# Two-layer model with gated recurrence, cross-attention, forgetting attention and squared-ReLU MLP

A Trainium2 kernel in Tile, and a series of changes to it. Each change is traced through the code, then its result is given.

The kernel handles 1024 tokens as two halves `h` of 512 columns, and each half passes through a recurrent mixer or forgetting attention, cross-attention and an MLP. Operands are split into a rounded part and a remainder, and `t3` turns each product into three TensorE matmuls, whose results VectorE and ScalarE take out of PSUM. The tags `pj`, `s`, `pt` and `o` have 2, 2, 3 and 1 PSUM buffers. Working tiles are allocated once, 58 in `self.R` and 25 in `self.F`, and handed out by first-in first-out `Slots` queues; the framework orders accesses to a tile as the code emits them, but nothing guards a Python name that still refers to a tile already returned. Generators and `weave` fix the order of emission, and weights are taken by `wnext` and `wpair` in the order in which `self.plan` lists them.

## The inputs

The reference program's inputs, by name, type and shape:

~~~text
x: float32 [1, 1024, 1024]
mem: float32 [1, 256, 1024]
norm_mix: float32 [2, 1024]
norm_mem: float32 [2, 1024]
w_mem_kv: float32 [2, 1024, 1024]
xa_q_gain: float32 [2, 128]
xa_k_gain: float32 [2, 128]
w_out: float32 [2, 1024, 1024]
norm_mlp: float32 [2, 1024]
w_mlp_in: float32 [2, 1024, 4096]
w_mlp_out: float32 [2, 4096, 1024]
w_in_a: float32 [1, 1024, 1536]
conv_w: float32 [1, 4, 512]
conv_b: float32 [1, 512]
w_rgate: float32 [1, 8, 64, 64]
b_rgate: float32 [1, 512]
w_igate: float32 [1, 8, 64, 64]
b_igate: float32 [1, 512]
lru_lambda: float32 [1, 512]
w_in_b: float32 [1, 1024, 2056]
b_forget: float32 [1, 8]
fox_q_gain: float32 [1, 64]
fox_k_gain: float32 [1, 64]
~~~

## The kernel

This version passes the check below. Parts that the changes do not touch are left out, as marked.

~~~python
import math
from collections import deque
from contextlib import ExitStack
import concourse.bass as bass
import concourse.tile as tile
from concourse import mybir
from concourse.masks import make_identity
from concourse._compat import with_exitstack
F32 = mybir.dt.float32
F32R = mybir.dt.float32r
I32 = mybir.dt.int32
AF = mybir.ActivationFunctionType
ALU = mybir.AluOpType
AX = mybir.AxisListType
PSUM = bass.MemoryType.PSUM
DRAM = bass.MemoryType.DRAM
P = 128
S = 1024
D = 1024
H = 512
KD = 8
M = 256
DFF = 4096
EPS = 1e-6
# ... lines 25 to 27 left out
MAGIC = 12582912.0
BIG = 3.0e38
GELU_C = math.sqrt(2.0 / math.pi)
PCOLS = {}
def _layout():
    n = 0
    for name, w in (
        ("gmix0", 8), ("gmix1", 8), ("gmem0", 8), ("gmem1", 8), ("gmlp0", 8), ("gmlp1", 8),
        ("xq0", 1), ("xq1", 1), ("xk0", 1), ("xk1", 1), ("conv", 16), ("convb", 4),
        ("br", 4), ("bi", 4), ("lam", 4), ("fq", 1), ("fk", 1), ("bf", 8),
    ):
        PCOLS[name] = (n, w)
        n += w
    return n
NPAR = _layout()
class Slots:
    def __init__(self, tiles):
        self.free_ = deque(tiles)
        self.low = len(tiles)
    def get(self):
        t = self.free_.popleft()
        self.low = min(self.low, len(self.free_))
        return t
    def put(self, *ts):
        for t in ts:
            self.free_.append(t)
def drain(g):
    for _ in g:
        pass
def advance(g, n=1):
    live = True
    for _ in range(n):
        if next(g, StopIteration) is StopIteration:
            live = False
            break
    return live
def weave(main, side, rate):
    acc = 0.0
    for _ in main:
        acc += rate
        k = int(acc)
        acc -= k
        advance(side, k)
def chain(*gs):
    for g in gs:
        yield from g
PRM = {
    "nz": 4,
    "xorder": 0,
    "in_a0": 0.3, "xq0": 0.7, "in_u1": 1.0,
    "in_g1": 1.0, "xq1": 1.0, "op0": 1.0, "op1": 0.3,
    "fp00": 1.0, "mid": 1.2, "fp10": 0.8, "fp11": 1.0, "opx": 0.8, "opl": 0.5,
    "cp_xa0": 0, "cp_xa1": 0, "cp_xb0": 0, "cp_xb1": 0, "cp_f00": 0, "cp_f01": 0, "cp_f10": 0, "cp_f11": 0,
    "cp_kv0": 0, "cp_kv1": 0,
    "pa": (1, 3), "pb0": (), "pb1": (), "pb2": (), "pm0": (), "pm1": (),
}
class Builder:
    NR = 58
    NF = 25
    FW = 515
    PB = {"pj": 2, "s": 2, "pt": 3, "o": 1}
    def __init__(self, ctx, tc, ins, out):
        self.tc, self.nc, self.ins, self.out = tc, tc.nc, ins, out
        nc = self.nc
        cst = ctx.enter_context(tc.tile_pool(name="cst", bufs=1))
        self.sm = ctx.enter_context(tc.tile_pool(name="sm", bufs=2))
        self.ps = ctx.enter_context(tc.tile_pool(name="ps", bufs=1, space=PSUM))
        self.dr = ctx.enter_context(tc.tile_pool(name="dr", bufs=1, space=DRAM))
        self.cst = cst
        self.R = Slots([cst.tile([P, 512], F32R, name=f"r{i}") for i in range(self.NR)])
        self.F = Slots([cst.tile([P, self.FW], F32, name=f"f{i}") for i in range(self.NF)])
        self.wraw = [cst.tile([P, 1056], F32, name=f"wr{i}") for i in range(2)]
        self.whi = [cst.tile([P, 1056], F32R, name=f"wh{i}") for i in range(3)]
        self.wlo = [cst.tile([P, 1056], F32R, name=f"wl{i}") for i in range(3)]
        self.par = cst.tile([P, NPAR], F32, name="par")
        nc.sync.dma_start(self.par, ins["par"])
        self.ident = cst.tile([P, P], F32, name="ident")
        make_identity(nc, self.ident)
        self.ones = cst.tile([P, P], F32, name="ones")
        nc.vector.memset(self.ones, 1.0)
        self.cD = cst.tile([P, 1], F32, name="cD")
        nc.vector.memset(self.cD, 1.0 / D)
        self.grp = None
        self.grp_prev, self.grp_cur = [], []
        self.plan = []
        self.wpos = self.wload = self.wrawn = 0
        self.rs_tok = [None, None]
# ... lines 115 to 117 left out
        self.uid = 0
        self.pool_parts = PRM["pa"]
        self.done = set()
        self.hid = {}
# ... lines 122 to 127 left out
    def nm(self, s):
        self.uid += 1
        return f"{s}_{self.uid}"
    def pc(self, name, i=0, n=1):
        a = PCOLS[name][0] + i
        return self.par[:, a:a + n]
    def psum(self, tag):
        return self.ps.tile([P, 512], F32, tag=tag, bufs=self.PB[tag], name=self.nm("ps" + tag))
    def small(self, n, tag, bufs=2):
        return self.sm.tile([P, n], F32, tag=tag, bufs=bufs, name=self.nm(tag))
    def after(self, later, earlier):
        self.tc.add_manual_dep(
            later.ins, earlier.ins.name,
            mybir.DependencyInfo(mybir.DependencyClass.NoSync, mybir.DependencyReason.DATA),
            reason="order")
    def tab(self, grp, *a, **k):
        i = self.nc.scalar.activation(*a, **k)
        if grp != self.grp:
            self.grp = grp
            self.grp_prev, self.grp_cur = self.grp_cur, []
            for p in self.grp_prev:
                self.after(i, p)
        else:
            self.after(i, self.grp_cur[0])
        self.grp_cur.append(i)
        return i
    def _wbuf(self, i, bufs):
        return bufs[i % len(bufs)][:, :self.plan[i][1]]
    def _wraw(self, upto):
        while self.wrawn < min(len(self.plan), upto):
            i = self.wrawn
            self.nc.sync.dma_start(self._wbuf(i, self.wraw), self.plan[i][0])
            self.wrawn += 1
    def _wsplit(self, upto):
        nc = self.nc
        while self.wload < min(len(self.plan), upto):
            i = self.wload
            self._wraw(i + 1)
            n = self.plan[i][1]
            parts = self.plan[i][2]
            raw, hi, lo = (self._wbuf(i, b) for b in (self.wraw, self.whi, self.wlo))
            for q in range(parts):
# ... lines 170 to 175 left out
    def wnext(self):
        i = self.wpos
        self.wpos += 1
        self._wsplit(i + 3)
        return self._wbuf(i, self.whi), self._wbuf(i, self.wlo)
    def wpair(self):
        i = self.wpos
        self.wpos += 2
        self._wsplit(i + 3)
        return [(self._wbuf(j, self.whi), self._wbuf(j, self.wlo)) for j in (i, i + 1)]
    def mm(self, out, terms):
        n = len(terms)
        for j, (a, b) in enumerate(terms):
            self.nc.tensor.matmul(out, lhsT=a, rhs=b, start=(j == 0), stop=(j == n - 1))
    def mmq(self, out, terms, q):
        n = len(terms)
        for j, (a, b) in enumerate(terms):
            self.nc.tensor.matmul(out, lhsT=a, rhs=b, start=(j == 0), stop=(j == n - 1))
            if (j + 1) % q == 0 and j + 1 < n:
                yield
    @staticmethod
    def t3(ah, al, bh, bl):
        return [(ah, bh), (ah, bl), (al, bh)]
    def rsqrt(self, v, n, tag):
        nc = self.nc
        y = self.small(n, tag)
        t = self.small(n, tag + "t")
        nc.vector.tensor_scalar(y.bitcast(I32), v.bitcast(I32), -0.5, float(0x5F3759DF), ALU.mult, ALU.add)
        for _ in range(3):
            nc.vector.tensor_tensor(t, y, y, ALU.mult)
            nc.vector.scalar_tensor_tensor(t, t, -0.5, v, ALU.mult, ALU.mult)
            nc.vector.scalar_tensor_tensor(y, t, 1.5, y, ALU.add, ALU.mult)
        return y
    def log1p_exp_negabs(self, z, n, tag):
        nc = self.nc
        V = nc.vector
# ... lines 212 to 237 left out
    def sqacc(self, k, h, xt, eng=None):
        nc = self.nc
        sq = self.F.get()
        nc.scalar.activation(sq[:, :H], xt, AF.Square)
        if k == 0:
            self.ss[h] = sq
        else:
            (eng or nc.gpsimd).tensor_tensor(self.ss[h][:, :H], self.ss[h][:, :H], sq[:, :H], ALU.add)
            self.F.put(sq)
    def split(self, xt, g, n=H):
        hi, lo = self.R.get(), self.R.get()
        self.nc.scalar.activation(hi[:, :n], xt, AF.Copy, scale=g)
        self.nc.vector.scalar_tensor_tensor(lo[:, :n], xt, g, hi[:, :n].bitcast(F32), ALU.mult, ALU.subtract)
        return hi, lo
    def split_sb(self, src, n=H):
        hi, lo = self.R.get(), self.R.get()
        self.nc.scalar.activation(hi[:, :n], src, AF.Copy)
        self.nc.vector.tensor_tensor(lo[:, :n], src, hi[:, :n].bitcast(F32), ALU.subtract)
        return hi, lo
    def norm_fin(self, h, bcast):
        drain(self.norm_fin_g(h, bcast))
    def norm_fin_g(self, h, bcast):
        nc = self.nc
        ss = self.ss[h]
        st = self.psum("o")
        for t in range(4):
            self.mm(st[:, t:t + 1], [(ss[:, t * P:(t + 1) * P], self.cD)])
        self.vx[h] = self.small(4, f"vx{h}")
        nc.vector.tensor_scalar(self.vx[h], st[:, :4], EPS, None, ALU.add)
        self.rs_tok[h] = self.rsqrt(self.vx[h], 4, f"rst{h}")
        self.F.put(ss)
        if bcast:
            yield
            dg = self.F.get()
            for t in range(4):
                nc.vector.tensor_scalar(dg[:, t * P:(t + 1) * P], self.ident, self.rs_tok[h][:, t:t + 1], None, ALU.mult)
            pb = self.psum("o")
            self.mm(pb, [(self.ones, dg[:, :H])])
            self.rsb[h] = dg
            nc.scalar.activation(dg[:, :H], pb, AF.Copy)
    def load_x(self, k, h, src):
        x = self.F.get()
        self.nc.sync.dma_start(x[:, :H], src[k, :, h * H:(h + 1) * H])
        return x
    def norm_split(self, h, g, src, stats):
        xs = self.xg[h] = []
        for k in range(8):
            x = self.load_x(k, h, src)
            if stats:
                self.sqacc(k, h, x[:, :H])
            xs.append(self.split(x[:, :H], self.pc(g, k)))
            self.F.put(x)
            yield
    def xg_free(self, h):
        for hi, lo in self.xg[h]:
            self.R.put(hi, lo)
    def tok_proj(self, xs, t, ws, n):
        ps = self.psum("pj")
        c = slice(t * P, (t + 1) * P)
        terms = []
        for k in range(8):
            wh, wl = ws[k // 4]
            s = slice((k % 4) * n, (k % 4 + 1) * n)
            terms += self.t3(xs[k][0][:, c], xs[k][1][:, c], wh[:, s], wl[:, s])
        yield from self.mmq(ps[:, :n], terms, 12)
        return ps
    def raw_stats(self, ps, raw, st, hd, dve):
        nc = self.nc
        if dve:
            nc.vector.tensor_copy(raw, ps[:, :M])
        else:
            nc.scalar.activation(raw, ps[:, :M], AF.Copy)
        sq = self.F.get()
        nc.scalar.activation(sq[:, :M], raw, AF.Square)
        nc.vector.reduce_sum(st, sq[:, :M].rearrange("p (a b) -> p a b", b=hd), AX.X)
        self.F.put(sq)
    def plan_kv(self, l, idx=range(8)):
        for c in idx:
            self.plan.append((self.ins["wkv"][l * 8 + c], 1024, 4))
    def kv(self, l):
# ... lines 318 to 324 left out
        for i in range(4):
            a, b = self.R.get(), self.R.get()
            rel += [a, b]
            for j in range(2):
# ... lines 329 to 332 left out
                xs.append((a[:, s], b[:, s]))
            sq = ss if i == 0 else self.F.get()
            nc.scalar.activation(sq[:, :H], raw[i][:, :H], AF.Square)
            if i:
                nc.gpsimd.tensor_tensor(ss[:, :H], ss[:, :H], sq[:, :H], ALU.add)
                self.F.put(sq)
        self.F.put(*raw)
# ... lines 340 to 345 left out
        for c in range(2):
            ws = self.wpair()
            for t in range(2):
                ps = yield from self.tok_proj(xs, t, ws, M)
                self.raw_stats(ps, kn[t][:, c * M:(c + 1) * M], kst[:, t * 4 + c * 2:t * 4 + c * 2 + 2], P, PRM[f"cp_kv{l}"])
                yield
        st = self.psum("o")
# ... lines 353 to 364 left out
        for t in range(2):
            v3 = kn[t][:, :H].rearrange("p (a b) -> p a b", b=P)
            nc.vector.tensor_tensor(v3, v3, rk[:, t * 4:(t + 1) * 4].unsqueeze(2).broadcast_to([P, 4, P]), ALU.mult)
        self.vM = [(self.R.get(), self.R.get()) for _ in range(2)]
        for c in range(2):
# ... lines 370 to 386 left out
            self.kT.append(kt)
        self.F.put(*kn)
    def kv_free(self):
        self.R.put(*self.kT)
        for a, b in self.vM:
            self.R.put(a, b)
    def xq_proj(self, h, l=0):
        nc = self.nc
        raw = [self.F.get() for _ in range(4)]
        st = self.small(16, "xst", 1)
        for c in range(2):
            ws = self.wpair()
            for t in range(4):
                ps = yield from self.tok_proj(self.xg[h], t, ws, M)
                self.raw_stats(ps, raw[t][:, c * M:(c + 1) * M], st[:, t * 4 + c * 2:t * 4 + c * 2 + 2], P, PRM[f"cp_x{'ab'[l]}{h}"])
                yield
        ve = self.small(4, "fve", 1)
        nc.vector.tensor_scalar(ve, self.vx[h], EPS, None, ALU.mult)
        for t in range(4):
            s4 = st[:, t * 4:(t + 1) * 4]
            nc.vector.tensor_scalar(s4, s4, 1.0 / 128, ve[:, t:t + 1], ALU.mult, ALU.add)
        r = self.rsqrt(st, 16, "xr")
        for t in range(4):
            v3 = raw[t][:, :H].rearrange("p (a b) -> p a b", b=P)
            nc.gpsimd.tensor_tensor(v3, v3, r[:, t * 4:(t + 1) * 4].unsqueeze(2).broadcast_to([P, 4, P]), ALU.mult)
        self.xraw = raw
    def xattn(self, h):
        nc = self.nc
        raw = self.xraw
        xqs = []
        for hd in range(4):
            pt = self.psum("pt")
            for t in range(4):
                nc.tensor.transpose(pt[:, t * P:(t + 1) * P], raw[t][:, hd * P:(hd + 1) * P], self.ident)
            xqs.append(self.split_sb(pt))
            yield
        self.F.put(*raw)
        pts = [[], []]
        def scores(pr):
            for t in range(4):
                sp = self.psum("s")
                for j in range(2):
                    qh, ql = xqs[2 * pr + j]
                    kt = self.kT[2 * pr + j]
                    c = slice(t * P, (t + 1) * P)
                    self.mm(sp[:, j * M:(j + 1) * M], self.t3(qh[:, c], ql[:, c], kt[:, :M], kt[:, M:]))
                nb = self.small(2, "xnb")
                nc.vector.reduce_max(nb, sp.rearrange("p (a b) -> p a b", b=M), AX.X)
                nc.vector.tensor_scalar(nb, nb, -1.0, None, ALU.mult)
# ... lines 436 to 442 left out
                for j in range(2):
                    nc.gpsimd.tensor_scalar(p[:, j * M:(j + 1) * M], p[:, j * M:(j + 1) * M], rc[:, j:j + 1], 0.0, ALU.mult, ALU.add)
                pts[pr].append(p)
                yield
# ... lines 447 to 449 left out
        def values(pr):
            pend = None
            o = None
            def pv(hd, mt, ph, pl, o):
                vh, vl = self.vM[mt]
                c = slice(hd * P, (hd + 1) * P)
                for q, (a, b) in enumerate(self.t3(vh[:, c], vl[:, c], ph, pl)):
                    nc.tensor.matmul(o, lhsT=a, rhs=b, start=(mt == 0 and q == 0), stop=(mt == 1 and q == 2))
                self.R.put(ph, pl)
                if mt == 1:
                    ys.append(self.split_sb(o))
            for j in range(2):
                hd = 2 * pr + j
                for mt in range(2):
# ... lines 464 to 466 left out
                    ph, pl = self.split_sb(pt)
                    if pend is not None:
                        pv(*pend)
                    if mt == 0:
# ... lines 471 to 477 left out
        a, b = scores(1), values(0)
        live = True
        while live:
            x1, x2 = advance(a), advance(b)
            live = x1 or x2
            yield
        yield from values(1)
    def plan_st(self, name, idx):
        for i in idx:
            self.plan.append((self.ins[name][i], 1024, 1))
    def plan_mv(self, name, idx=range(4)):
        for i in idx:
            self.plan.append((self.ins[name][i], 1024, 4))
    def proj_T(self, xs, tag="pj"):
        wh, wl = self.wnext()
        ps = self.psum(tag)
        terms = []
        for k in range(8):
            c = slice(k * P, (k + 1) * P)
            terms += self.t3(wh[:, c], wl[:, c], xs[k][0], xs[k][1])
        yield from self.mmq(ps, terms, 6)
        return ps
    def lru_init(self):
        nc = self.nc
        self.halo = [self.cst.tile([P, 3], F32, name=f"halo{m}") for m in range(4)]
        self.hsl = [self.cst.tile([P, 1], F32, name=f"hsl{m}") for m in range(4)]
        for m in range(4):
            nc.vector.memset(self.halo[m], 0.0)
    def lru_setup(self):
        nc = self.nc
        lam = self.pc("lam", 0, 4)
        L = self.log1p_exp_negabs(lam, 4, "spl")
# ... lines 510 to 512 left out
        self.sp4 = self.cst.tile([P, 4], F32, name="sp4")
        self.sp8 = self.cst.tile([P, 4], F32, name="sp8")
# ... lines 515 to 549 left out
    def lru_gate(self, h, m, ps):
        nc = self.nc
        g, t = self.F.get(), self.F.get()
        G, T = g[:, :H], t[:, :H]
        nc.vector.tensor_tensor(G, ps, self.rsb[h][:, :H], ALU.mult)
        nc.scalar.activation(T, G, AF.Square)
        nc.gpsimd.tensor_scalar(T, T, 0.044715, 1.0, ALU.mult, ALU.add)
        nc.gpsimd.tensor_tensor(T, T, G, ALU.mult)
        self.tab("e", T, T, AF.Tanh, scale=GELU_C)
        nc.vector.scalar_tensor_tensor(G, T, 1.0, G, ALU.add, ALU.mult)
        self.F.put(t)
        return g
    def lru_scan(self, h, ri):
        nc = self.nc
        V = nc.vector
# ... lines 565 to 586 left out
        for m in range(4):
            r, i = ri[m]
            inv = r0s[m]
            nc.gpsimd.tensor_tensor(r[:, n], r[:, n], inv[:, n], ALU.mult)
            V.tensor_tensor(i[:, n], i[:, n], r[:, n], ALU.mult)
            V.tensor_scalar(inv[:, n], inv[:, n], 2.0, -1.0, ALU.mult, ALU.add)
            V.tensor_tensor_scan(r[:, n], inv[:, n], i[:, n], 0.0 if h == 0 else self.hsl[m], ALU.mult, ALU.add)
            if h == 0:
                V.tensor_copy(self.hsl[m], r[:, 511:512])
# ... lines 596 to 599 left out
    def lru_out(self, h, gts):
        self.ymix[h] = []
        n = slice(0, H)
        for g, r in zip(gts, self.hs[h]):
            self.nc.vector.scalar_tensor_tensor(g[:, n], g[:, n], 0.5, r[:, n], ALU.mult, ALU.mult)
            self.ymix[h].append(self.split_sb(g[:, n]))
            self.F.put(g, r)
            yield
    def outproj(self, h, ks, src, dst, gain, last):
        nc = self.nc
        if last and gain is not None:
            self.xg[h] = []
            self.x[h] = []
        for m in range(8):
# ... lines 614 to 617 left out
            for i, k in enumerate(ks):
                c = slice(i * P, (i + 1) * P)
                terms += self.t3(wh[:, c], wl[:, c], *(self.ymix[h][k] if k < 4 else self.ymem[h][k - 4]))
            yield from self.mmq(ps, terms, 6)
            xv = x[:, :H]
            nc.vector.tensor_tensor(xv, xv, ps, ALU.add)
            if last:
                self.sqacc(m, h, xv, None if gain is None else nc.vector)
            if dst is not None:
                nc.sync.dma_start(dst[m, :, h * H:(h + 1) * H], xv)
            if last and gain is not None:
                self.xg[h].append(self.split(xv, self.pc(gain, m)))
                self.x[h].append(x)
            else:
                self.F.put(x)
            yield
        for k in ks:
            self.R.put(*(self.ymix[h][k] if k < 4 else self.ymem[h][k - 4]))
    def outproj2(self, h, k0, k1, src, gain, side):
        nc = self.nc
# ... lines 638 to 640 left out
        def terms(ks, ws):
            t = []
            for i, k in enumerate(ks):
                c = slice(i * P, (i + 1) * P)
                t += self.t3(ws[0][:, c], ws[1][:, c], *(self.ymix[h][k] if k < 4 else self.ymem[h][k - 4]))
            return t
        def part(ps, ks, first, last):
            ts = terms(ks, self.wnext())
            for j, (a, b) in enumerate(ts):
                nc.tensor.matmul(ps, lhsT=a, rhs=b, start=(first and j == 0), stop=(last and j == len(ts) - 1))
                if j == 5:
                    yield
        for m in range(n):
            pss.append(self.psum(tags[m]))
            yield from part(pss[m], k0, True, False)
            advance(side, 2)
            yield
        drain(side)
        self.xg[h] = []
        self.x[h] = []
        for m in range(8):
            x = self.load_x(m, h, src)
            if m == n:
                pss.append(self.psum("pj"))
                yield from part(pss[m], k0, True, False)
            yield from part(pss[m], k1, False, True)
            xv = x[:, :H]
            nc.vector.tensor_tensor(xv, xv, pss[m], ALU.add)
            self.sqacc(m, h, xv, nc.vector)
            self.xg[h].append(self.split(xv, self.pc(gain, m)))
            self.x[h].append(x)
            yield
        for k in k0 + k1:
            self.R.put(*(self.ymix[h][k] if k < 4 else self.ymem[h][k - 4]))
    def kv_gw_free(self):
        self.kv_free()
        for a, b in self.gw:
            self.R.put(a, b)
        yield
    def plan_mlp(self, l):
        w1 = [(self.ins["w1"][l * 32 + m], 1024, 1) for m in range(32)]
        w2 = [(self.ins["w2"][l * 32 + i], 1024, 1) for i in range(32)]
        self.plan += w1[0:4]
        for g in range(8):
            self.plan += w1[4 * (g + 1):4 * (g + 1) + 2]
            self.plan += w2[4 * g:4 * g + 4]
            self.plan += w1[4 * (g + 1) + 2:4 * (g + 2)]
    def mlp_z(self, m, hs, hook=None):
        nc = self.nc
        wh, wl = self.wnext()
        for h in hs:
            xs = self.xg[h]
            ps = self.psum("pj")
            terms = []
            for k in range(8):
                c = slice(k * P, (k + 1) * P)
                terms += self.t3(wh[:, c], wl[:, c], xs[k][0], xs[k][1])
            yield from self.mmq(ps, terms, 6)
            if hook is not None and h == 1:
                hook()
            r = self.F.get()
            n = slice(0, H)
            nc.vector.scalar_tensor_tensor(r[:, n], ps, 0.0, self.rsb[h][:, n], ALU.max, ALU.mult)
            hi, lo = self.R.get(), self.R.get()
            nc.scalar.activation(hi, r[:, n], AF.Square)
            nc.gpsimd.tensor_tensor(r[:, n], r[:, n], r[:, n], ALU.mult)
            nc.vector.tensor_tensor(lo, r[:, n], hi.bitcast(F32), ALU.subtract)
            self.F.put(r)
            self.hid[(m, h)] = (hi, lo)
            yield
    def mlp_early(self, nz):
        for m in range(nz):
            yield from self.mlp_z(m, (0,))
    def mlp(self, l, src, nz, nxt=None):
        nc = self.nc
        hid = self.hid
        for m in range(4):
            drain(self.mlp_z(m, (1,) if m < nz else (0, 1), (lambda: self.norm_fin(1, True)) if m == 0 else None))
        self.x[0] = [self.load_x(k, 0, src) for k in range(8)]
        for g in range(8):
            if g < 7:
                for m in range(4 * g + 4, 4 * g + 6):
                    drain(self.mlp_z(m, (0, 1)))
            else:
                for h in range(2):
                    self.xg_free(h)
                    self.F.put(self.rsb[h])
                if l == 0:
                    advance(nxt)
                    self.xg[0] = []
            for c in range(4):
                wh, wl = self.wnext()
                for d in range(2):
                    dm = 2 * c + d
                    for h in range(2):
                        ps = self.psum("pj")
                        terms = []
                        for kk in range(4):
                            s = slice(kk * M + d * P, kk * M + (d + 1) * P)
                            terms += self.t3(wh[:, s], wl[:, s], *hid[(4 * g + kk, h)])
                        self.mm(ps, terms)
                        x = self.x[h][dm][:, :H]
                        nc.vector.tensor_tensor(x, x, ps, ALU.add)
                        if g == 7:
                            if l == 0:
                                nc.sync.dma_start(self.xs[dm, :, h * H:(h + 1) * H], x)
                                self.sqacc(dm, h, x, nc.vector if h == 0 else None)
                                if h == 0:
                                    self.xg[0].append(self.split(x, self.pc("gmix1", dm)))
                            else:
                                nc.sync.dma_start(self.out[dm, :, h * H:(h + 1) * H], x)
                            self.F.put(self.x[h][dm])
            for m in range(4 * g, 4 * g + 4):
                for h in range(2):
                    self.R.put(*hid[(m, h)])
            if g < 7:
                for m in range(4 * g + 6, 4 * g + 8):
                    drain(self.mlp_z(m, (0, 1)))
    def fox_setup(self):
        nc = self.nc
        self.tri = self.cst.tile([P, P], F32, name="tri")
        nc.gpsimd.memset(self.tri, 1.0)
        nc.gpsimd.affine_select(out=self.tri, in_=self.tri, pattern=[[1, P]], base=0,
                                channel_multiplier=-1, compare_op=ALU.is_ge, fill=0.0)
        self.idr = self.cst.tile([P, P], F32R, name="idr")
        nc.scalar.activation(self.idr, self.ident, AF.Copy)
        self.msk = self.cst.tile([P, P], F32R, name="msk")
        t = self.F.get()
        nc.gpsimd.memset(t[:, :P], 0.0)
        nc.gpsimd.affine_select(out=t[:, :P], in_=t[:, :P], pattern=[[-1, P]], base=0,
                                channel_multiplier=1, compare_op=ALU.is_ge, fill=1.0e30)
        nc.scalar.activation(self.msk, t[:, :P], AF.Copy)
        self.F.put(t)
        self.gk8 = self.cst.tile([P, 1], F32, name="gk8")
        nc.vector.tensor_scalar(self.gk8, self.pc("fk"), -0.125, None, ALU.mult)
        self.cs = self.dr.tile([2, 32, P], F32, name="cscr")
        self.kscr = self.dr.tile([2, 8, 2, 64, H], F32, name="kscr")
        self.qscr = self.dr.tile([2, 8, 2, 64, H], F32, name="qscr")
        self.yscr = self.dr.tile([4, P, H], F32, name="yscr")
        self.carry = None
    def plan_fox(self, c):
        for w in ("wkb", "wqb"):
            self.plan_mv(w, (2 * c, 2 * c + 1))
        for kk in range(2):
            self.plan.append((self.ins[f"wvb{c}"][kk], 1024 if c else 1056, 4))
    def fox_proj(self, h, c):
        nc = self.nc
        xs = self.xg[h]
        rs = self.rs_tok[h]
        raw = [self.F.get() for _ in range(4)]
        st = self.small(32, "fst", 1)
        for w in range(2):
            ws = self.wpair()
            for t in range(4):
                ps = yield from self.tok_proj(xs, t, ws, M)
                self.raw_stats(ps, raw[t][:, w * M:(w + 1) * M], st[:, t * 8 + w * 4:t * 8 + w * 4 + 4], 64, PRM[f"cp_f{h}{c}"])
                yield
        ve = self.small(4, "fve", 1)
        nc.vector.tensor_scalar(ve, self.vx[h], EPS, None, ALU.mult)
        for t in range(4):
            s8 = st[:, t * 8:(t + 1) * 8]
            nc.vector.tensor_scalar(s8, s8, 1.0 / 64, ve[:, t:t + 1], ALU.mult, ALU.add)
        r = self.rsqrt(st, 32, "fr")
        for t in range(4):
            v3 = raw[t][:, :H].rearrange("p (a b) -> p a b", b=64)
            nc.vector.tensor_tensor(v3, v3, r[:, t * 8:(t + 1) * 8].unsqueeze(2).broadcast_to([P, 8, 64]), ALU.mult)
        def trans(i):
            pt = self.psum("pt")
            for t in range(4):
                nc.tensor.transpose(pt[:, t * P:(t + 1) * P], raw[t][:, i * P:(i + 1) * P], self.ident)
            hi, lo = self.split(pt, self.gk8 if i < 2 else self.pc("fq"))
            scr = self.kscr if i < 2 else self.qscr
            hd = 4 * c + 2 * (i % 2)
            for j, x in enumerate((hi, lo)):
                nc.sync.dma_start(scr[h, hd:hd + 2, j], x.bitcast(F32))
            self.R.put(hi, lo)
        if c == 0:
            fl = self.small(32, "fl", 1)
            fl3 = fl.rearrange("p (a t) -> p a t", t=4)
        ws = self.wpair()
        n = 256 if c else 264
        for t in range(4):
            ps = yield from self.tok_proj(xs, t, ws, n)
            v = self.R.get()
            v4 = v.rearrange("p (a b) -> p a b", b=P)
            src = ps[:, :M].rearrange("p (a b) -> p a b", b=64)
            nc.scalar.activation(v4[:, :, 0:64], src, AF.Copy, scale=rs[:, t:t + 1])
            nc.vector.scalar_tensor_tensor(v4[:, :, 64:128], src, rs[:, t:t + 1],
                                           v4[:, :, 0:64].bitcast(F32), ALU.mult, ALU.subtract)
            self.vst[(4 * h + t, c)] = v
# ... lines 831 to 839 left out
    def fox_decay(self, h, fl):
        nc = self.nc
        L = self.log1p_exp_negabs(fl, 32, "lf")
# ... lines 843 to 852 left out
        if h == 0:
            nc.vector.memset(pre3[:, :, 0], 0.0)
        else:
            nc.vector.tensor_copy(pre3[:, :, 0], self.carry)
        for t in range(4):
# ... lines 858 to 865 left out
        ct = self.sm.tile([32, P], F32, tag="ct", bufs=1, name=self.nm("ct"))
# ... lines 867 to 869 left out
    def fox_load(self, h, hd):
        nc = self.nc
        qs = []
        for j in range(2):
            q = self.R.get()
            nc.gpsimd.dma_start(q, self.qscr[h, hd, j:j + 1].broadcast_to([2, 64, H]))
            qs.append(q)
        ks = []
        for b in range(h + 1):
            k = self.R.get()
            nc.gpsimd.dma_start(k, self.kscr[b, hd].rearrange("a p t -> (a p) t"))
            ks.append(k)
        return qs, ks
    def fox_ck(self, h, hd):
        ck = []
        for b in range(h + 1):
            c = self.F.get()
            self.nc.sync.dma_start(c[:, :H], self.cs[b, hd * 4:(hd + 1) * 4].rearrange("a b -> (a b)").unsqueeze(0).broadcast_to([P, H]))
            ck.append(c)
        return ck
    def fox_scores(self, h, hd, qk, ps):
# ... lines 891 to 893 left out
        for i in range(4):
            row, mn = [], None
            for b in range(h + 1):
                n = H if b < h else (i + 1) * P
                sp = self.psum("s")
                c = slice(i * P, (i + 1) * P)
# ... lines 900 to 916 left out
            for s, n in row:
                nc.gpsimd.tensor_scalar(s[:, :n], s[:, :n], rc, 0.0, ALU.mult, ALU.add)
            ps.append([s for s, _ in row])
            yield
        self.R.put(*qs, *ks)
        self.F.put(*ck)
    def fox_pv(self, h, hd, ps):
# ... lines 924 to 926 left out
        def pv(j, c, ph, pl):
            v = self.vst[(j, hd // 4)][:, (hd % 4) * P:(hd % 4 + 1) * P]
            nc.tensor.matmul(o[:, c], lhsT=v, rhs=ph[:, c], start=(j == 0), stop=False)
            nc.tensor.matmul(o[:, c], lhsT=v, rhs=pl[:, c], start=False, stop=(j == nj - 1))
            self.R.put(ph, pl)
        pend = None
        for j in range(nj):
            b, jj = j // 4, j % 4
            lo_i = jj if b == h else 0
            pt = self.psum("pt")
            for i in range(lo_i, 4):
# ... lines 938 to 942 left out
            if jj == 3:
                self.F.put(*[row[b] for row in ps])
            if pend is not None:
                pv(*pend)
            pend = (j, c, ph, pl)
# ... lines 948 to 951 left out
        n = slice(0, H)
        a, b = (slice(0, 64), slice(64, 128)) if hd % 2 == 0 else (slice(64, 128), slice(0, 64))
        nc.scalar.activation(self.osum[a, n], o[b, :], AF.Copy)
        nc.vector.tensor_tensor(self.osum[a, n], self.osum[a, n], o[a, :], ALU.add)
        if hd % 2:
            if h == 0:
                nc.sync.dma_start(self.yscr[hd // 2], self.osum[:, n])
            else:
                self.ymix[h].append(self.split_sb(self.osum[:, n]))
            self.F.put(self.osum)
        yield
    def fox(self, h):
# ... lines 964 to 966 left out
        for hd in range(9):
            while hd < 8 and (h, hd // 4) not in self.done:
                yield
            if hd < 8:
                ps = []
                if qk is None:
                    qk = self.fox_load(h, hd)
                sc = self.fox_scores(h, hd, qk, ps)
                qk = None
            else:
                sc = iter(())
            pv = self.fox_pv(h, hd - 1, pend) if hd else iter(())
            live = True
            rows = 0
            while live:
                live = advance(sc)
                rows += 1
                for _ in range(1 + h):
                    live = advance(pv) or live
                yield
            pend = ps
    def run(self):
        self.xs = self.dr.tile([8, P, S], F32, name="xspill")
        nc = self.nc
        xT = self.ins["xT"]
        K_M, K_X, K_0, K_1 = [4, 5, 6, 7], [0, 1, 2, 3], [0, 1], [2, 3]
        self.plan_st("wina", range(4))
        for m in range(4):
            self.plan_kv(0, (2 * m, 2 * m + 1))
            self.plan_st("wina", (4 + m,))
        self.plan_mv("wxqa")
        self.plan_mv("wxqa")
        self.plan_st("wina", range(8))
        self.plan_st("wout0", range(8))
        w0 = self.ins["wout0"]
        self.plan += [(w0[m, :, 0:512], 512, 1) for m in range(7)]
        self.plan += [(w0[m, :, 512:1024], 512, 1) for m in range(7)]
        self.plan += [(w0[7, :, 0:512], 512, 1), (w0[7, :, 512:1024], 512, 1)]
        self.plan_mlp(0)
        self.plan_kv(1)
        self.plan_mv("wxqb")
        self.plan_fox(0)
        self.plan_fox(1)
        self.plan += [(self.ins["wout1m"][m], 512, 1) for m in range(8)]
        self.plan_mv("wxqb")
        self.plan_fox(0)
        self.plan_fox(1)
        self.plan += [(self.ins["wout1x"][m], 512, 1) for m in range(8)]
        self.plan += [(self.ins["wout1m"][m], 512, 1) for m in range(8)]
        self.plan += [(self.ins["w1"][32 + m], 1024, 1) for m in range(PRM["nz"])]
        self.plan += [(self.ins["wout1x"][m], 512, 1) for m in range(8)]
        self.plan_mlp(1)
        self._wraw(1)
        nrm = [self.norm_split(h, "gmix0", xT, True) for h in range(2)]
        advance(nrm[0], 4)
        self._wraw(2)
        drain(nrm[0])
        kv = self.kv(0)
        gts = [[], []]
        ris = [{}, {}]
        def in_a0():
            ucs = {}
            h = 0
            nf = self.norm_fin_g(h, True)
            ps = []
            self.lru_init()
            for m in range(4):
                ps.append((yield from self.proj_T(self.xg[h], "pj" if m < 2 else "s")))
                if m < 2:
                    advance(nf)
                    yield
                if m == 1:
                    for j in range(2):
                        ucs[j] = self.lru_u(h, j, ps[j])
                    self.lru_setup()
                    advance(kv)
                elif m > 1:
                    ucs[m] = self.lru_u(h, m, ps[m])
# ... lines 1045 to 1047 left out
            for m in range(4):
                for _ in range(4):
                    advance(kv)
                    yield
                ps = yield from self.proj_T(self.xg[h])
# ... lines 1053 to 1056 left out
            self.F.put(self.rsb[h])
            drain(kv)
        ucs1 = {}
        def in_u1():
            for m in range(4):
                ps = yield from self.proj_T(self.xg[1])
                ucs1[m] = self.lru_u(1, m, ps)
                yield
        def in_g1():
            for m in range(4):
                ps = yield from self.proj_T(self.xg[1])
                gts[1].append(self.lru_gate(1, m, ps))
                yield
            self.F.put(self.rsb[1])
        side = nrm[1]
        weave(in_a0(), side, PRM["in_a0"])
        drain(side)
        lru0 = chain(self.lru_scan(0, ris[0]), self.lru_out(0, gts[0]))
        weave(self.xq_proj(0), lru0, PRM["xq0"])
        drain(lru0)
        self.xg_free(0)
        self.norm_fin(1, True)
        xa0 = self.xattn(0)
        weave(self.xq_proj(1), xa0, PRM["xq1"])
        weave(in_u1(), xa0, PRM["in_u1"])
        drain(xa0)
        for m in range(4):
            ris[1][m] = self.lru_gates(1, m, ucs1[m])
        side = [self.xattn(1), self.lru_scan(1, ris[1])]
        side = chain(*side[::-1 if PRM["xorder"] else 1])
        weave(in_g1(), side, PRM["in_g1"])
        self.xg_free(1)
        side = chain(side, self.lru_out(1, gts[1]))
        weave(self.outproj(0, K_M + K_X, xT, self.xs, None, True), side, PRM["op0"])
        side = chain(side, self.kv_gw_free())
        ns = self.norm_split(0, "gmlp0", self.xs, False)
        self.norm_fin(0, True)
        weave(self.outproj2(1, K_M, K_X, xT, "gmlp0", side), ns, PRM["op1"])
        drain(ns)
        kv = self.kv(1)
        self.pool_parts = PRM["pm0"]
        self.mlp(0, self.xs, 0, kv)
        self.fox_setup()
        self.norm_fin(0, False)
        drain(kv)
        self.vst = {}
        drain(self.xq_proj(0, 1))
        self.norm_fin(1, False)
        xa = self.xattn(0)
        self.pool_parts = PRM["pb0"]
        weave(self.fox_proj(0, 0), xa, PRM["fp00"])
        drain(xa)
        fx = self.fox(0)
        opm = self.outproj(0, K_M, self.xs, self.xs, None, False)
# ... lines 1111 to 1128 left out
        def early():
            yield from self.outproj(0, K_X, self.xs, self.xs, None, True)
            self.norm_fin(0, True)
            ns = self.norm_split(0, "gmlp1", self.xs, False)
            op = self.outproj(1, K_M, self.xs, self.xs, None, False)
            for k, _ in enumerate(op):
                if k % 4 == 3:
                    advance(ns)
                yield
            drain(ns)
            yield from self.mlp_early(NZ)
        NZ = PRM["nz"]
# ... lines 1141 to 1148 left out
def kernel_body(ctx: ExitStack, tc: tile.TileContext, ins, out):
    Builder(ctx, tc, ins, out).run()
def _pack(inp):
    import numpy as np
    f = {k: np.ascontiguousarray(np.asarray(v)) for k, v in inp.items()}
    C = np.ascontiguousarray
    def st(w):
        k, n = w.shape
        return C(w.reshape(k // P, P, n // P, P).transpose(2, 1, 0, 3).reshape(n // P, P, k))
    def mv(w, width=256, kc=4):
        k, n = w.shape
        return C(w.reshape(k // (P * kc), kc, P, n // width, width).transpose(3, 0, 2, 1, 4)
                 .reshape(-1, P, kc * width))
# ... lines 1162 to 1191 left out
    def put(name, a):
        s, w = PCOLS[name]
        par[:, s:s + w] = a
    def cols(v):
        return v.reshape(-1, P).T
# ... lines 1197 to 1207 left out
    put("fq", np.tile(f["fox_q_gain"][0], 2)[:, None])
    put("fk", np.tile(f["fox_k_gain"][0], 2)[:, None])
# ... lines 1210 to 1212 left out
def kernel(**inputs):
# ... lines 1214 to 1219 left out
    for name, a in arrays.items():
        feed[f"in_{name}_dram"] = a
        args[name] = nc.dram_tensor(f"in_{name}_dram", a.shape, mybir.dt.from_np(a.dtype), kind="ExternalInput").ap()
    out = nc.dram_tensor("out_0_dram", (8, P, S), F32, kind="ExternalOutput").ap()
# ... lines 1224 to 1229 left out
~~~

## The check

Each version is built for the chip and then run in the instruction-level simulator with its race detector on. The run must end, and the outputs must be finite and agree with the reference within bounds. A version can fail by a data race (a PSUM bank conflict among them), a semaphore race, a deadlock, NaN or inf, wrong values, a read of memory that it has not written, or a refusal by the build. The simulator fills memory that was never written with NaN and refuses most reads of bytes that still belong to an earlier tile. Tile gives a tile its slot at its first write; tiles of one tag take their slots in the order in which the code first writes them, while other ready work may be reordered; a deadlock over slots is found when the kernel is built.

## Change 1, to the kernel above

~~~diff
--- before.py
+++ after.py
@@ -71,7 +71,12 @@
 def chain(*gs):
     for g in gs:
         yield from g
+CHOICE = {f"v3_{a}{b}": range(5) for a in range(2) for b in range(2)}
+CHOICE.update({f"x3_{a}{b}": range(5) for a in "ab" for b in range(2)})
+CHOICE["nz"] = range(5)
 PRM = {
+    "v3_00": 0, "v3_01": 0, "v3_10": 0, "v3_11": 0,
+    "x3_a0": 4, "x3_a1": 4, "x3_b0": 4, "x3_b1": 4,
     "nz": 4,
     "xorder": 0,
     "in_a0": 0.3, "xq0": 0.7, "in_u1": 1.0,
@@ -408,7 +413,7 @@
         r = self.rsqrt(st, 16, "xr")
         for t in range(4):
             v3 = raw[t][:, :H].rearrange("p (a b) -> p a b", b=P)
-            nc.gpsimd.tensor_tensor(v3, v3, r[:, t * 4:(t + 1) * 4].unsqueeze(2).broadcast_to([P, 4, P]), ALU.mult)
+            (nc.gpsimd if t < PRM[f"x3_{'ab'[l]}{h}"] else nc.vector).tensor_tensor(v3, v3, r[:, t * 4:(t + 1) * 4].unsqueeze(2).broadcast_to([P, 4, P]), ALU.mult)
         self.xraw = raw
     def xattn(self, h):
         nc = self.nc
@@ -677,10 +682,10 @@
         for a, b in self.gw:
             self.R.put(a, b)
         yield
-    def plan_mlp(self, l):
+    def plan_mlp(self, l, nz):
         w1 = [(self.ins["w1"][l * 32 + m], 1024, 1) for m in range(32)]
         w2 = [(self.ins["w2"][l * 32 + i], 1024, 1) for i in range(32)]
-        self.plan += w1[0:4]
+        self.plan += w1[nz:4] + (w1[0:4] if nz else [])
         for g in range(8):
             self.plan += w1[4 * (g + 1):4 * (g + 1) + 2]
             self.plan += w2[4 * g:4 * g + 4]
@@ -696,7 +701,7 @@
                 c = slice(k * P, (k + 1) * P)
                 terms += self.t3(wh[:, c], wl[:, c], xs[k][0], xs[k][1])
             yield from self.mmq(ps, terms, 6)
-            if hook is not None and h == 1:
+            if hook is not None:
                 hook()
             r = self.F.get()
             n = slice(0, H)
@@ -714,8 +719,16 @@
     def mlp(self, l, src, nz, nxt=None):
         nc = self.nc
         hid = self.hid
-        for m in range(4):
-            drain(self.mlp_z(m, (1,) if m < nz else (0, 1), (lambda: self.norm_fin(1, True)) if m == 0 else None))
+        nf = self.norm_fin_g(1, True)
+        step = lambda: advance(nf)
+        if nz:
+            for m in range(nz, 4):
+                drain(self.mlp_z(m, (0,), step))
+            for m in range(4):
+                drain(self.mlp_z(m, (1,), step))
+        else:
+            for m in range(4):
+                drain(self.mlp_z(m, (0, 1), step))
         self.x[0] = [self.load_x(k, 0, src) for k in range(8)]
         for g in range(8):
             if g < 7:
@@ -803,7 +816,7 @@
         r = self.rsqrt(st, 32, "fr")
         for t in range(4):
             v3 = raw[t][:, :H].rearrange("p (a b) -> p a b", b=64)
-            nc.vector.tensor_tensor(v3, v3, r[:, t * 8:(t + 1) * 8].unsqueeze(2).broadcast_to([P, 8, 64]), ALU.mult)
+            (nc.gpsimd if t < PRM[f"v3_{h}{c}"] else nc.vector).tensor_tensor(v3, v3, r[:, t * 8:(t + 1) * 8].unsqueeze(2).broadcast_to([P, 8, 64]), ALU.mult)
         def trans(i):
             pt = self.psum("pt")
             for t in range(4):
@@ -1002,7 +1015,7 @@
         self.plan += [(w0[m, :, 0:512], 512, 1) for m in range(7)]
         self.plan += [(w0[m, :, 512:1024], 512, 1) for m in range(7)]
         self.plan += [(w0[7, :, 0:512], 512, 1), (w0[7, :, 512:1024], 512, 1)]
-        self.plan_mlp(0)
+        self.plan_mlp(0, 0)
         self.plan_kv(1)
         self.plan_mv("wxqb")
         self.plan_fox(0)
@@ -1015,7 +1028,7 @@
         self.plan += [(self.ins["wout1m"][m], 512, 1) for m in range(8)]
         self.plan += [(self.ins["w1"][32 + m], 1024, 1) for m in range(PRM["nz"])]
         self.plan += [(self.ins["wout1x"][m], 512, 1) for m in range(8)]
-        self.plan_mlp(1)
+        self.plan_mlp(1, PRM["nz"])
         self._wraw(1)
         nrm = [self.norm_split(h, "gmix0", xT, True) for h in range(2)]
         advance(nrm[0], 4)
~~~

The change splits `norm_fin(1, True)` in `mlp` into steps of `norm_fin_g` that the `mlp_z` hook advances for either half, passes `nz` to `plan_mlp`, and makes two multiplies' engines selectable. Two things are to be checked: whether `plan_mlp` lists `w1` blocks in the order of the `wnext` calls, and whether `self.rsb[1]` is written before each `h == 1` pass of `mlp_z` reads it, for both `nz` values.

`plan_mlp(0, 0)` lists `w1[0:4]` and an empty second list, and the `else` branch takes `m` 0 to 3. `plan_mlp(1, PRM["nz"])` with 4 lists the empty `w1[4:4]` and then `w1[0:4]`; `range(nz, 4)` is empty and the next loop takes 0 to 3. The order matches for both layers.

`norm_fin_g(1, True)` has one `yield`: the first `advance` writes `self.rs_tok[1]` and returns `self.ss[1]`, and the second assigns `self.rsb[1]`. With `nz` 0 the hook fires at `m` 0 for `h` 0 and again for `h` 1, so both steps precede the first read.

With `nz` 4 each call has `hs` equal to `(1,)`. At `m` 0 the hook steps once, and `scalar_tensor_tensor` then reads the tile that `mlp(0, ...)` gave back with `self.F.put(self.rsb[h])`. Sixteen `sqacc` calls and twelve takes in `xq_proj(0, 1)` have since made 28 takes from a first-in first-out queue of at most 25 tiles, so that tile has been handed out again. The new `self.rsb[1]` appears only at `m` 1, so `hid[(0, 1)]` is scaled by foreign data and the second half's output is wrong.

Verdict: it gives wrong values.

Result: the version gave wrong values.

~~~text
output 0 (1, 1024, 1024): relative error 5.242e+04 (under 2e-2 is asked for); farthest at (0, 786, 684): -11911451.0 for 5.478987693786621
~~~

## Change 2, to the kernel above

This one passes the check and is taken as given; some later changes start from it.

~~~diff
--- before.py
+++ after.py
@@ -71,7 +71,12 @@
 def chain(*gs):
     for g in gs:
         yield from g
+CHOICE = {f"v3_{a}{b}": range(5) for a in range(2) for b in range(2)}
+CHOICE.update({f"x3_{a}{b}": range(5) for a in "ab" for b in range(2)})
+CHOICE["nz"] = range(5)
 PRM = {
+    "v3_00": 0, "v3_01": 0, "v3_10": 0, "v3_11": 0,
+    "x3_a0": 4, "x3_a1": 4, "x3_b0": 4, "x3_b1": 4,
     "nz": 4,
     "xorder": 0,
     "in_a0": 0.3, "xq0": 0.7, "in_u1": 1.0,
@@ -803,7 +808,7 @@
         r = self.rsqrt(st, 32, "fr")
         for t in range(4):
             v3 = raw[t][:, :H].rearrange("p (a b) -> p a b", b=64)
-            nc.vector.tensor_tensor(v3, v3, r[:, t * 8:(t + 1) * 8].unsqueeze(2).broadcast_to([P, 8, 64]), ALU.mult)
+            (nc.gpsimd if t < PRM[f"v3_{h}{c}"] else nc.vector).tensor_tensor(v3, v3, r[:, t * 8:(t + 1) * 8].unsqueeze(2).broadcast_to([P, 8, 64]), ALU.mult)
         def trans(i):
             pt = self.psum("pt")
             for t in range(4):
~~~

## Change 3, on top of change 2

~~~diff
--- before.py
+++ after.py
@@ -413,7 +413,7 @@
         r = self.rsqrt(st, 16, "xr")
         for t in range(4):
             v3 = raw[t][:, :H].rearrange("p (a b) -> p a b", b=P)
-            nc.gpsimd.tensor_tensor(v3, v3, r[:, t * 4:(t + 1) * 4].unsqueeze(2).broadcast_to([P, 4, P]), ALU.mult)
+            (nc.gpsimd if t < PRM[f"x3_{'ab'[l]}{h}"] else nc.vector).tensor_tensor(v3, v3, r[:, t * 4:(t + 1) * 4].unsqueeze(2).broadcast_to([P, 4, P]), ALU.mult)
         self.xraw = raw
     def xattn(self, h):
         nc = self.nc
@@ -682,10 +682,10 @@
         for a, b in self.gw:
             self.R.put(a, b)
         yield
-    def plan_mlp(self, l):
+    def plan_mlp(self, l, nz):
         w1 = [(self.ins["w1"][l * 32 + m], 1024, 1) for m in range(32)]
         w2 = [(self.ins["w2"][l * 32 + i], 1024, 1) for i in range(32)]
-        self.plan += w1[0:4]
+        self.plan += w1[nz:4] + (w1[0:4] if nz else [])
         for g in range(8):
             self.plan += w1[4 * (g + 1):4 * (g + 1) + 2]
             self.plan += w2[4 * g:4 * g + 4]
@@ -719,8 +719,16 @@
     def mlp(self, l, src, nz, nxt=None):
         nc = self.nc
         hid = self.hid
-        for m in range(4):
-            drain(self.mlp_z(m, (1,) if m < nz else (0, 1), (lambda: self.norm_fin(1, True)) if m == 0 else None))
+        nf = self.norm_fin_g(1, True)
+        step = lambda: advance(nf)
+        if nz:
+            for m in range(nz, 4):
+                drain(self.mlp_z(m, (0,), step))
+            for m in range(4):
+                drain(self.mlp_z(m, (1,), lambda: drain(nf)))
+        else:
+            for m in range(4):
+                drain(self.mlp_z(m, (0, 1), step))
         self.x[0] = [self.load_x(k, 0, src) for k in range(8)]
         for g in range(8):
             if g < 7:
@@ -1007,7 +1015,7 @@
         self.plan += [(w0[m, :, 0:512], 512, 1) for m in range(7)]
         self.plan += [(w0[m, :, 512:1024], 512, 1) for m in range(7)]
         self.plan += [(w0[7, :, 0:512], 512, 1), (w0[7, :, 512:1024], 512, 1)]
-        self.plan_mlp(0)
+        self.plan_mlp(0, 0)
         self.plan_kv(1)
         self.plan_mv("wxqb")
         self.plan_fox(0)
@@ -1020,7 +1028,7 @@
         self.plan += [(self.ins["wout1m"][m], 512, 1) for m in range(8)]
         self.plan += [(self.ins["w1"][32 + m], 1024, 1) for m in range(PRM["nz"])]
         self.plan += [(self.ins["wout1x"][m], 512, 1) for m in range(8)]
-        self.plan_mlp(1)
+        self.plan_mlp(1, PRM["nz"])
         self._wraw(1)
         nrm = [self.norm_split(h, "gmix0", xT, True) for h in range(2)]
         advance(nrm[0], 4)
~~~

The change advances `norm_fin_g` through the `mlp_z` hook, stepwise or drained depending on `nz`, keeps the hook's `h == 1` condition, passes `nz` to `plan_mlp`, and makes the `xq_proj` multiply's engine selectable. Two things are to be checked: whether the `w1` order in `plan_mlp` matches the `wnext` calls, and whether `norm_fin_g` has set `self.rsb[1]` before `mlp_z` first reads it in the `nz == 0` branch.

`plan_mlp(0, 0)` lists `w1[0:4]` with an empty second list, and the `else` branch calls `wnext` once for each `m` from 0 to 3. For layer 1 `w1[4:4]` is empty and `w1[0:4]` follows, while `range(nz, 4)` is empty and the loop over `range(4)` takes those four. The weights match in both layers.

`norm_fin_g(1, True)` stops at one `yield` after writing `self.rs_tok[1]`; `self.rsb[1]` is assigned in the second step. In the `else` branch the hook `step` makes one step per firing, and `mlp_z` fires it only under `h == 1`. At `m` 0 the `h` 0 half fires nothing, and the `h` 1 half makes the first step only.

The following `scalar_tensor_tensor` therefore reads the old `self.rsb[1]`, which `in_g1` returned with `self.F.put(self.rsb[1])`. Since then `outproj`'s eight `sqacc` calls, `norm_split`'s eight loads and `outproj2`'s sixteen takes make 32 takes from a queue of 25 tiles, so other data fill it. `hid[(0, 1)]` of layer 0 is wrongly scaled, and the wrong values flow on to the output.

Verdict: it gives wrong values.

Result: the version gave wrong values.

~~~text
output 0 (1, 1024, 1024): relative error 3.395e+01 (under 2e-2 is asked for); farthest at (0, 556, 341): -5972.31787109375 for -5.402019023895264
~~~

## Change 4, on top of change 2

~~~diff
--- before.py
+++ after.py
@@ -413,7 +413,7 @@
         r = self.rsqrt(st, 16, "xr")
         for t in range(4):
             v3 = raw[t][:, :H].rearrange("p (a b) -> p a b", b=P)
-            nc.gpsimd.tensor_tensor(v3, v3, r[:, t * 4:(t + 1) * 4].unsqueeze(2).broadcast_to([P, 4, P]), ALU.mult)
+            (nc.gpsimd if t < PRM[f"x3_{'ab'[l]}{h}"] else nc.vector).tensor_tensor(v3, v3, r[:, t * 4:(t + 1) * 4].unsqueeze(2).broadcast_to([P, 4, P]), ALU.mult)
         self.xraw = raw
     def xattn(self, h):
         nc = self.nc
@@ -682,10 +682,10 @@
         for a, b in self.gw:
             self.R.put(a, b)
         yield
-    def plan_mlp(self, l):
+    def plan_mlp(self, l, nz):
         w1 = [(self.ins["w1"][l * 32 + m], 1024, 1) for m in range(32)]
         w2 = [(self.ins["w2"][l * 32 + i], 1024, 1) for i in range(32)]
-        self.plan += w1[0:4]
+        self.plan += w1[nz:4] + (w1[0:4] if nz else [])
         for g in range(8):
             self.plan += w1[4 * (g + 1):4 * (g + 1) + 2]
             self.plan += w2[4 * g:4 * g + 4]
@@ -701,7 +701,7 @@
                 c = slice(k * P, (k + 1) * P)
                 terms += self.t3(wh[:, c], wl[:, c], xs[k][0], xs[k][1])
             yield from self.mmq(ps, terms, 6)
-            if hook is not None and h == 1:
+            if hook is not None:
                 hook()
             r = self.F.get()
             n = slice(0, H)
@@ -719,8 +719,16 @@
     def mlp(self, l, src, nz, nxt=None):
         nc = self.nc
         hid = self.hid
-        for m in range(4):
-            drain(self.mlp_z(m, (1,) if m < nz else (0, 1), (lambda: self.norm_fin(1, True)) if m == 0 else None))
+        nf = self.norm_fin_g(1, True)
+        step = lambda: advance(nf)
+        if nz:
+            for m in range(nz, 4):
+                drain(self.mlp_z(m, (0,), step))
+            for m in range(4):
+                drain(self.mlp_z(m, (1,), lambda: drain(nf)))
+        else:
+            for m in range(4):
+                drain(self.mlp_z(m, (0, 1), step))
         self.x[0] = [self.load_x(k, 0, src) for k in range(8)]
         for g in range(8):
             if g < 7:
@@ -1007,7 +1015,7 @@
         self.plan += [(w0[m, :, 0:512], 512, 1) for m in range(7)]
         self.plan += [(w0[m, :, 512:1024], 512, 1) for m in range(7)]
         self.plan += [(w0[7, :, 0:512], 512, 1), (w0[7, :, 512:1024], 512, 1)]
-        self.plan_mlp(0)
+        self.plan_mlp(0, 0)
         self.plan_kv(1)
         self.plan_mv("wxqb")
         self.plan_fox(0)
@@ -1020,7 +1028,7 @@
         self.plan += [(self.ins["wout1m"][m], 512, 1) for m in range(8)]
         self.plan += [(self.ins["w1"][32 + m], 1024, 1) for m in range(PRM["nz"])]
         self.plan += [(self.ins["wout1x"][m], 512, 1) for m in range(8)]
-        self.plan_mlp(1)
+        self.plan_mlp(1, PRM["nz"])
         self._wraw(1)
         nrm = [self.norm_split(h, "gmix0", xT, True) for h in range(2)]
         advance(nrm[0], 4)
~~~

The change runs the `mlp_z` hook for both halves, steps `norm_fin_g` with it when `nz` is zero and drains it at `h == 1` otherwise, passes `nz` to `plan_mlp`, and makes the `xq_proj` multiply's engine selectable. Two things are to be checked: whether `self.rsb[1]` is complete before `mlp_z` first reads it in each branch, and whether `plan_mlp` lists `w1` in the order of the `wnext` calls.

`norm_fin_g(1, True)` has one `yield`: before it `self.rs_tok[1]` is written and `self.ss[1]` returned, and after it `self.rsb[1]` is assigned and filled from `pb`. With `nz` 0, `m` 0 has `hs` equal to `(0, 1)`. The hook for `h` 0 makes the first step and the hook for `h` 1 the second, and only then does `scalar_tensor_tensor` read `self.rsb[1]`. With `nz` 4, `range(nz, 4)` is empty, and `drain(nf)` at `m` 0 makes both steps before the first read. Later hooks find the generator exhausted, so `self.ss[1]` goes back to `self.F` once.

`plan_mlp(0, 0)` lists `w1[0:4]` alone, and the `else` branch takes `m` 0 to 3. For layer 1 the empty `w1[4:4]` is followed by `w1[0:4]`, which the loop over `range(4)` takes in that order.

In `xq_proj` the four `x3_` keys exist and hold 4, so `t < 4` is true for every `t` and the multiply stays on GpSimd. Each read finds the tile and weights meant for it.

Verdict: it passes the check.

Result: the version passed the check.

## Change 5, to the kernel above

~~~diff
--- before.py
+++ after.py
@@ -714,8 +714,16 @@
     def mlp(self, l, src, nz, nxt=None):
         nc = self.nc
         hid = self.hid
-        for m in range(4):
-            drain(self.mlp_z(m, (1,) if m < nz else (0, 1), (lambda: self.norm_fin(1, True)) if m == 0 else None))
+        nf = self.norm_fin_g(1, True)
+        step = lambda: advance(nf)
+        if nz:
+            for m in range(nz, 4):
+                drain(self.mlp_z(m, (0,), step))
+            for m in range(4):
+                drain(self.mlp_z(m, (1,), step))
+        else:
+            for m in range(4):
+                drain(self.mlp_z(m, (0, 1), step))
         self.x[0] = [self.load_x(k, 0, src) for k in range(8)]
         for g in range(8):
             if g < 7:
~~~

The change replaces the single `norm_fin(1, True)` hook in `mlp` by a hook on each of its `mlp_z` calls for `m` 0 to 3 that advances `norm_fin_g(1, True)` one step, and branches on `nz`. Two things are to be checked: whether the `mlp_z` calls of each branch take weights in the order of `plan_mlp`, and whether the hook's `h == 1` condition lets `norm_fin_g` write `self.rsb[1]` before `mlp_z` first reads it.

`plan_mlp` lists `w1[0:4]` for either layer. With `nz` 0 the `else` branch calls `mlp_z` for `m` 0 to 3, one `wnext` each. With `nz` 4 `range(nz, 4)` is empty, and the loop over `range(4)` makes the same four calls. The weights are taken in the listed order.

`norm_fin_g(1, True)` needs two steps: the first ends at the `yield` with `self.rs_tok[1]` written, and the second assigns `self.rsb[1]`. `step` makes one step per firing, and `if hook is not None and h == 1:` lets it fire once per `m`. In layer 0 at `m` 0, the `h` 0 half fires nothing and the `h` 1 half makes only the first step.

`scalar_tensor_tensor` then reads the `self.rsb[1]` that `in_g1` had returned; at least 32 later takes by `outproj`, `norm_split` and `outproj2` have passed through the 25 tiles of `self.F`, so it holds foreign data. The right tile arrives at `m` 1. Layer 1 repeats the fault, since `(1,)` also gives one step at `m` 0. `hid[(0, 1)]` is wrong in both layers, and these wrong squares reach the output.

Verdict: it gives wrong values.

Result: the version gave wrong values.

~~~text
output 0 (1, 1024, 1024): relative error 1.431e+17 (under 2e-2 is asked for); farthest at (0, 604, 98): 1.307339556439615e+20 for 7.813750267028809
~~~
